# A change to a kernel

A Trainium2 kernel in raw Bass. Each change is traced through the code before it is run; then its result is given, and at the end why.

## The inputs

From the reference program:

~~~python
D_MODEL = 2048
BATCH = 1
SEQ = 256
DEPTH = 1
HEAD_DIM = 128
A_HEADS = 8
A_WIDTH = A_HEADS * HEAD_DIM
IDX_HEADS = 16
IDX_DIM = 64
TOPK_MAX = 256
B_HEADS = 4
B_WIDTH = B_HEADS * 2 * HEAD_DIM
Q_BLOCK = 128
ROPE_THETA = 10000.0
NORM_EPS = 1e-6
SUBLN_EPS = 1e-5
SPLIT_SIZES = (
    A_WIDTH, A_WIDTH, A_WIDTH, A_WIDTH,
    IDX_HEADS * IDX_DIM, IDX_DIM, IDX_HEADS,
    B_WIDTH, B_WIDTH, B_WIDTH, B_WIDTH,
    D_MODEL, D_MODEL,
)
IN_COLS = sum(SPLIT_SIZES)
kernel_name = 'hybrid_dsa_diffattn_gated_merge'
_drawn_inputs = setup_inputs
def setup_inputs(seed: int = 0) -> dict:
    key = jax.random.key(seed)
    ks = jax.random.split(key, 16)
    f32 = jnp.float32
    x = jax.random.normal(ks[0], (BATCH, SEQ, D_MODEL), f32)
    positions = jnp.broadcast_to(jnp.arange(SEQ, dtype=jnp.int32), (BATCH, SEQ))
    norm_gain = 1.0 + 0.02 * jax.random.normal(ks[1], (DEPTH, D_MODEL), f32)
    w_in = jax.random.normal(ks[2], (DEPTH, D_MODEL, IN_COLS), f32) * D_MODEL ** -0.5
    a_q_gain = 1.0 + 0.02 * jax.random.normal(ks[3], (DEPTH, HEAD_DIM), f32)
    a_k_gain = 1.0 + 0.02 * jax.random.normal(ks[4], (DEPTH, HEAD_DIM), f32)
    b_q_gain = 1.0 + 0.02 * jax.random.normal(ks[5], (DEPTH, HEAD_DIM), f32)
    b_k_gain = 1.0 + 0.02 * jax.random.normal(ks[6], (DEPTH, HEAD_DIM), f32)
    lambda_q1 = 0.1 * jax.random.normal(ks[7], (DEPTH, HEAD_DIM), f32)
    lambda_k1 = 0.1 * jax.random.normal(ks[8], (DEPTH, HEAD_DIM), f32)
    lambda_q2 = 0.1 * jax.random.normal(ks[9], (DEPTH, HEAD_DIM), f32)
    lambda_k2 = 0.1 * jax.random.normal(ks[10], (DEPTH, HEAD_DIM), f32)
    b_subln_gain = 1.0 + 0.02 * jax.random.normal(ks[11], (DEPTH, 2 * HEAD_DIM), f32)
    w_o_a = jax.random.normal(ks[12], (DEPTH, A_WIDTH, D_MODEL), f32) * A_WIDTH ** -0.5
    w_o_b = jax.random.normal(ks[13], (DEPTH, B_WIDTH, D_MODEL), f32) * B_WIDTH ** -0.5
    w_out = jax.random.normal(ks[14], (DEPTH, D_MODEL, D_MODEL), f32) * D_MODEL ** -0.5
    return {'x': x, 'positions': positions, 'norm_gain': norm_gain, 'w_in': w_in,
            'a_q_gain': a_q_gain, 'a_k_gain': a_k_gain, 'b_q_gain': b_q_gain, 'b_k_gain': b_k_gain,
            'lambda_q1': lambda_q1, 'lambda_k1': lambda_k1, 'lambda_q2': lambda_q2, 'lambda_k2': lambda_k2,
            'b_subln_gain': b_subln_gain, 'w_o_a': w_o_a, 'w_o_b': w_o_b, 'w_out': w_out}
def setup_inputs(seed=0):
    import zlib
    import numpy as np
    out = dict(_drawn_inputs(seed))
    spreads = {}
    factors = {'norm_gain': 4.18,
     'a_q_gain': 8.0,
     'a_k_gain': 8.0,
     'b_q_gain': 8.0,
     'b_k_gain': 8.0,
     'lambda_k1': 57.728,
     'lambda_q2': 7.039,
     'lambda_k2': 4.773,
     'b_subln_gain': 27.199,
     'lambda_q1': 8.0}
    for name, (base, spread) in spreads.items():
        noise = np.random.default_rng([zlib.crc32(name.encode()), seed]).standard_normal(out[name].shape)
        drawn = base * np.exp(spread * noise) if base else spread * noise
        out[name] = __import__('jax').numpy.asarray(drawn.astype(out[name].dtype))
    for name, factor in factors.items():
        out[name] = (out[name] * factor).astype(out[name].dtype)
    return out
~~~

## The kernel

This version passes the check below. Parts that the changes do not touch are left out, as marked.

~~~python
from contextlib import ExitStack
import concourse.bass as bass
from concourse import mybir
from concourse.alu_op_type import AluOpType as ALU
ACT = mybir.ActivationFunctionType
F32 = mybir.dt.float32
F32R = mybir.dt.float32r
I32 = mybir.dt.int32
P = 128
D = 2048
S = 256
RT = S // P
KT = D // P
HD = 128
IDX_HEADS, IDX_DIM = 16, 64
TOPK = S // 4
A_HEADS, B_HEADS = 8, 4
NORM_EPS, SUBLN_EPS = 1e-6, 1e-5
LAMBDA_INIT = 0.2
SCALE = HD ** -0.5
IDX_SCALE = IDX_HEADS ** -0.5 * IDX_DIM ** -0.5
CW = 512
X_CUTS = (0, 256, 512, 1024, 1536, 2048)
CK = 8
RING = 4
WARM_A, WARM_B = 6, 2
KIWI = IDX_DIM + IDX_HEADS
A_W = A_HEADS * HD
COL = {}
# ... lines 30 to 34 left out
IN_COLS = _at
C_QI, C_QK, C_V, C_G, C_M = 0, 2, 10, 14, 18
C_O = 26
U_O = C_O * CK
U_W = U_O + 8 * 4
U_END = U_W + 4 * CK
C_INDEX = 11
U_TOPK = 15 * CK
U_A = 16 * CK
U_B = U_A + 4 * A_HEADS
U_OGT = U_B + 8 * B_HEADS
U_KIWI = 16
NEG = -1.0e30
MARK = -3.0e38
# ... lines 49 to 51 left out
ROUND = 12582912.0
PI_BELOW = 3.1415925
HALF_PI = 1.5707963267948966
def build_layer(nc, x, positions, inv_freq, norm_gain, w_in, a_q_gain, a_k_gain, b_q_gain, b_k_gain,
# ... lines 56 to 58 left out
    with ExitStack() as ctx:
        place = [-(-nc.sbuf_base // 64) * 64]
        def sb(name, shape, dt=F32, at=None):
            size = 4
            for n in shape[1:]:
                size *= n
            offset = place[0] if at is None else at
            if at is None:
                place[0] += -(-size // 64) * 64
                assert place[0] <= nc.sbuf_usable_end, (name, place[0])
            return nc.alloc_sbuf_tensor_at(name, shape, dt, offset=offset)
        def sem(name):
            return ctx.enter_context(nc.semaphore(name))
        raw = sb("raw", [P, RING, 2, CW])
        hi = sb("hi", [P, RING, 2, CW], F32R)
        lo = sb("lo", [P, RING, 2, CW], F32R)
        hT_hi = sb("hT_hi", [P, KT, S], F32R)
        hT_lo = sb("hT_lo", [P, KT, S], F32R)
        qk_at = place[0]
        qkT = sb("qkT", [P, 5 * 8, S])
        ogT_hi = sb("ogT_hi", [P, KT, S], F32R, at=qk_at)
        ogT_lo = sb("ogT_lo", [P, KT, S], F32R, at=qk_at + 4 * KT * S)
        QI, QA, KA, QB, KB = 0, 8, 16, 24, 32
        v = sb("v", [P, RT, 2 * A_W])
        g = sb("g", [P, RT, 2 * A_W])
        m_at = place[0]
        m = sb("m", [P, RT, 2 * D])
        xr = m[:, 0, :].rearrange("p (r d) -> p r d", r=RT)
        kiwi_raw = m[:, 1, 0:KT * KIWI].rearrange("p (k n) -> p k n", k=KT)
        kiwi_hi = sb("kiwi_hi", [P, KT, KIWI], F32R, at=m_at + 4 * (2 * D + KT * KIWI))
        kiwi_lo = sb("kiwi_lo", [P, KT, KIWI], F32R, at=m_at + 4 * (2 * D + 2 * KT * KIWI))
        ident = sb("ident", [P, P])
        stage = sb("stage", [P, RT, CW])
        roped = sb("roped", [P, RT, CW])
        swapped = sb("swapped", [P, RT, CW])
        QB_COLS = 3 * P
        work_flat = [stage[:, :, :].rearrange("p r n -> p (r n)"),
                     roped[:, :, :].rearrange("p r n -> p (r n)"),
                     swapped[:, :, :].rearrange("p r n -> p (r n)")]
        masked = [work_flat[0][:, i * QB_COLS:(i + 1) * QB_COLS] for i in range(2)]
        probs = [work_flat[1][:, i * QB_COLS:(i + 1) * QB_COLS] for i in range(2)]
        probsT = [work_flat[2][:, i * QB_COLS:(i + 1) * QB_COLS] for i in range(2)]
        rel = masked
        score = sb("score", [P, QB_COLS])
        bias_a = sb("bias_a", [P, QB_COLS])
        bias_b = sb("bias_b", [P, QB_COLS])
        kiT = sb("kiT", [P, S])
        w_idx = sb("w_idx", [P, RT, IDX_HEADS])
        sub_gain = sb("sub_gain", [P, 2 * HD])
        gain_rows = sb("gain_rows", [KT, P])
        gainT = sb("gainT", [P, KT])
        top8 = sb("top8", [P, 2, 8])
        pos_i = sb("pos_i", [P, RT], I32)
        pos_f = sb("pos_f", [P, RT])
        half = sb("half", [P, 8])
        small = sb("small", [P, 96])
        ss_x, ms_x, rstd = small[:, 0:2], small[:, 2:4], small[:, 4:6]
        ss_h, ms_h, r_h = small[:, 8:16], small[:, 16:24], small[:, 24:32]
        lam_s, lam_e, neg_lam = small[:, 32:34], small[:, 34:36], small[:, 36:37]
# ... lines 118 to 126 left out
        def phases(n):
            return v1[:, 64 + 128 * n:192 + 128 * n]
# ... lines 129 to 137 left out
        ps = ctx.enter_context(nc.psum_tensor("ps", [P, 8, CW], F32))
        T0, S0 = 4, 6
        x_landed = [sem(f"x_landed_{i}") for i in range(len(X_CUTS) - 1)]
        consts_landed = sem("consts_landed")
# ... lines 142 to 149 left out
        hi_ready, lo_ready, unit_done = sem("hi_ready"), sem("lo_ready"), sem("unit_done")
        kiwi_hi_ready, kiwi_lo_ready, kiwi_done = sem("kiwi_hi_ready"), sem("kiwi_lo_ready"), sem("kiwi_done")
        chunk_out, tail_out = sem("chunk_out"), sem("tail_out")
        split_T, split_hi, split_lo = sem("split_T"), sem("split_hi"), sem("split_lo")
        gainT_psum, gainT_ready = sem("gainT_psum"), sem("gainT_ready")
        reduced, sin_ready = sem("reduced"), sem("sin_ready")
        lam_exps = sem("lam_exps")
        x_squares, rstd_ready = sem("x_squares"), sem("rstd_ready")
        h_squares, r_h_ready, rope_done = sem("h_squares"), sem("r_h_ready"), sem("rope_done")
        qk_transposed, qkT_ready = sem("qk_transposed"), sem("qkT_ready")
        kiwi_out, ki_roped, ki_transposed, kiT_ready = (sem("kiwi_out"), sem("ki_roped"),
                                                        sem("ki_transposed"), sem("kiT_ready"))
        idx_scores, idx_relu, idx_added = sem("idx_scores"), sem("idx_relu"), sem("idx_added")
        scores, neg_max_ready, probs_ready = sem("scores"), sem("neg_max_ready"), sem("probs_ready")
        probsT_psum, probsT_ready, heads_psum, og_ready = (sem("probsT_psum"), sem("probsT_ready"),
                                                           sem("heads_psum"), sem("og_ready"))
        mixed = sem("mixed")
        o_squares, r_o_ready = sem("o_squares"), sem("r_o_ready")
        gates_ready = sem("gates_ready")
        merged = sem("merged")
        last_rows = sem("last_rows")
        dve_wrote, act_wrote = sem("dve_wrote"), sem("act_wrote")
        block = ctx.enter_context(nc.Block())
        @block.sync
        def _(sp):
            def load_x(j):
                at = slice(X_CUTS[j], X_CUTS[j + 1])
                sp.dma_start(xr[:, :, at], x_rows[:, :, at]).then_inc(x_landed[j], 16)
            def load(slot, u, weights, k0, col):
                if not isinstance(u, int) or u >= RING:
                    sp.wait_ge(lo_ready, u - (RING - 1))
                src = weights[0][k0 * P:(k0 + 2) * P, bass.ds(col, CW)].rearrange("(k p) n -> p k n", p=P)
                sp.dma_start(raw[:, slot], src).then_inc(raw_landed[slot], 16)
            def load_chunk(c, col):
                for i in range(CK):
                    load(i % RING, c * CK + i, w_in, 2 * i, col)
            for i in range(CK):
# ... lines 187 to 190 left out
                if i == 4:
                    sp.dma_start(pos_i[:, :], positions[0].rearrange("(r p) -> p r", p=P),
                                  allow_slow_non_contiguous=True).then_inc(consts_landed, 16)
                    sp.dma_start(freq, inv_freq[0].partition_broadcast(P)).then_inc(consts_landed, 16)
                    for j, row in enumerate((a_q_gain, a_k_gain, b_q_gain, b_k_gain)):
# ... lines 196 to 234 left out
        def _(pool):
            nc.gpsimd.memset(ident[:, :], 0.0).then_inc(pool_wrote, 1)
            nc.gpsimd.memset(bias_b[:, :], 0.0).then_inc(pool_wrote, 1)
            nc.gpsimd.memset(half[:, :], -0.5).then_inc(pool_wrote, 1)
# ... lines 239 to 246 left out
            wrote = [3]
            def root(out, mean, total, n, width, eps):
                nc.gpsimd.tensor_scalar(mean, total, 1.0 / n, eps, ALU.mult, ALU.add).then_inc(pool_wrote, 1)
                wrote[0] = wrote[0] + 1
                pool.wait_ge(pool_wrote, wrote[0])
                return nc.gpsimd.tensor_tensor(out, mean, half[:, 0:width], ALU.pow)
            pool.wait_ge(x_squares, 1)
            root(rstd, ms_x, ss_x, D, RT, NORM_EPS).then_inc(rstd_ready, 1)
            for n in range(8):
                pool.wait_ge(h_squares, n + 1)
                root(r_h, ms_h, ss_h, HD, 8, NORM_EPS).then_inc(r_h_ready, 1)
            for h in range(B_HEADS):
                pool.wait_ge(o_squares, h + 1)
                root(r_o, ms_o, ss_o, 2 * HD, RT, SUBLN_EPS).then_inc(r_o_ready, 1)
        @block.tensor
        def _(pe):
            mm = nc.tensor.matmul
            def unit(u, slot, k0, s_hi, s_lo, bank, first, last, rows_done=None):
# ... lines 265 to 282 left out
                for j, r in order:
                    a_hi = s_hi[:, k0 + j, r * P:(r + 1) * P]
                    a_lo = s_lo[:, k0 + j, r * P:(r + 1) * P]
                    o = ps[:, bank + r, :]
                    mm(o, a_hi, hi[:, slot, j], start=first and j == 0, stop=False)
                    mm(o, a_hi, lo[:, slot, j], start=False, stop=False)
                    ins = mm(o, a_lo, hi[:, slot, j], start=False, stop=last and j == 1)
                    if rows_done is not None and j == 1 and r == 0:
                        ins.then_inc(rows_done, 1)
                ins.then_inc(unit_done, 1)
            def w_in_unit(c, i, parity):
                if isinstance(c, int) and c == 0:
                    pe.wait_ge(split_lo, i + 1)
                if i == 0 and (not isinstance(c, int) or c >= 2):
                    pe.wait_ge(chunk_out, c - 1)
                unit(c * CK + i, i % RING, 2 * i, hT_hi, hT_lo, 2 * parity, i == 0, i == CK - 1)
            def transpose_roped(n):
                pe.wait_ge(rope_done, n + 1)
                if not isinstance(n, int) or n > 0:
                    pe.wait_ge(qkT_ready, n)
                for b in range(4):
                    for r in range(RT):
                        o = ps[:, T0 + b // 2, (b % 2) * S + r * P:(b % 2) * S + (r + 1) * P]
                        ins = nc.tensor.transpose(o, roped[:, r, b * P:(b + 1) * P], ident[:, :])
                ins.then_inc(qk_transposed, 1)
            def transpose_step(rows, bank):
                for b in range(2):
                    for r in range(RT):
                        o = ps[:, bank, b * S + r * P:b * S + (r + 1) * P]
                        ins = nc.tensor.transpose(o, rows(b, r), ident[:, :])
                ins.then_inc(split_T, 1)
            def warm_up(count):
                for _ in range(count):
                    mm(ps[:, S0 + 1, 0:P], ident[:, :], ident[:, :], start=True, stop=True)
            pe.wait_ge(ident_ready, 1)
            warm_up(WARM_A)
            pe.wait_ge(gain_landed, 16)
            nc.tensor.transpose(ps[:, 0, 0:KT], gain_rows[:, :], ident[0:KT, 0:KT]).then_inc(gainT_psum, 1)
            def transpose_x(n):
                if 256 * n in X_CUTS:
                    pe.wait_ge(x_landed[X_CUTS.index(256 * n)], 16)
                if n >= 4:
                    pe.wait_ge(split_lo, n - 3)
                transpose_step(lambda b, r: xr[:, r, (2 * n + b) * P:(2 * n + b + 1) * P], 4 + n % 4)
            transpose_x(0)
            transpose_x(1)
            warm_up(WARM_B)
            pe.wait_ge(gainT_ready, 1)
            for i in range(CK):
                if i in (1, 2, 3):
                    transpose_x(2 * i)
                    transpose_x(2 * i + 1)
                w_in_unit(0, i, 0)
            for i in range(CK):
                if i == 6:
                    pe.wait_ge(split_lo, 8)
                    transpose_roped(0)
                w_in_unit(1, i, 1)
            for c in (2, 3):
                for i in range(CK):
                    if c == 2 and i == 2:
                        pe.wait_ge(kiwi_lo_ready, 1)
                        for k in range(KT):
                            for r in range(RT):
                                a_hi, a_lo = hT_hi[:, k, r * P:(r + 1) * P], hT_lo[:, k, r * P:(r + 1) * P]
                                o = ps[:, S0 + r, 0:KIWI]
                                mm(o, a_hi, kiwi_hi[:, k], start=k == 0, stop=False)
                                mm(o, a_hi, kiwi_lo[:, k], start=False, stop=False)
                                ins = mm(o, a_lo, kiwi_hi[:, k], start=False, stop=k == KT - 1)
                        ins.then_inc(kiwi_done, 1)
                    if c == 3 and i == 0:
                        pe.wait_ge(ki_roped, 1)
                        for r in range(RT):
                            ins = nc.tensor.transpose(ps[:, S0, r * P:(r + 1) * P], kr[:, r, :], ident[:, :])
                        ins.then_inc(ki_transposed, 1)
                    if i == 6:
                        transpose_roped(c - 1)
                    w_in_unit(c, i, c % 2)
            with pe.Fori(0, 3) as pair:
                for parity in range(2):
                    c = pair * 2 + (4 + parity)
                    for i in range(CK):
                        if i == 6:
                            transpose_roped(c - 1)
                        w_in_unit(c, i, parity)
            def index_scores(h):
                if h < 2:
                    pe.wait_ge(kiT_ready, 1)
                    pe.wait_ge(qkT_ready, 2)
                else:
                    pe.wait_ge(idx_relu, h - 1)
                a = (h % 2) * IDX_DIM
                q = qkT[a:a + IDX_DIM, QI + h // 2, :]
                k = kiT[a:a + IDX_DIM, :]
                o = ps[:, S0 + h % 2, :]
                mm(o[:, 0:P], q[:, 0:P], k[:, 0:P], start=True, stop=True)
                mm(o[:, P:P + S], q[:, P:S], k[:, :], start=True, stop=True).then_inc(idx_scores, 1)
            def qk_scores(q_block, k_block, bank):
                o = ps[:, bank, :]
                mm(o[:, 0:P], qkT[:, q_block, 0:P], qkT[:, k_block, 0:P], start=True, stop=True)
                mm(o[:, P:P + S], qkT[:, q_block, P:S], qkT[:, k_block, :],
                   start=True, stop=True).then_inc(scores, 1)
            def transpose_probs(src, head):
                for b in range(3):
                    ins = nc.tensor.transpose(ps[:, T0 + head % 2, b * P:(b + 1) * P],
                                              src[:, b * P:(b + 1) * P], ident[:, :])
                ins.then_inc(probsT_psum, 1)
            def weighted_values(pT, bank, col, width):
                o = ps[:, bank, :]
                mm(o[:, 0:width], pT[:, 0:P], v[:, 0, col:col + width], start=True, stop=True)
                mm(o[:, width:2 * width], pT[:, P:2 * P], v[:, 0, col:col + width], start=True, stop=False)
                mm(o[:, width:2 * width], pT[:, 2 * P:3 * P], v[:, 1, col:col + width],
                   start=False, stop=True).then_inc(heads_psum, 1)
            for c in range(10, C_O):
                for i in range(CK):
# ... lines 398 to 402 left out
                    if U_A <= u < U_B:
                        h, step = divmod(u - U_A, 4)
                        if step == 0:
                            if h < 2:
                                pe.wait_ge(idx_relu, IDX_HEADS)
                                pe.wait_ge(qkT_ready, 10)
                            else:
                                pe.wait_ge(og_ready, h - 1)
                            qk_scores(QA + h, KA + h, S0 + h % 2)
# ... lines 412 to 436 left out
            def merged_step(t):
                if t % 2 == 0:
                    pe.wait_ge(merged, t // 2 + 1)
                pe.wait_ge(split_lo, 16 + t - 1)
                transpose_step(lambda b, r: stage[:, r, (2 * (t % 2) + b) * P:(2 * (t % 2) + b + 1) * P],
                               T0 + t % 2)
# ... lines 443 to 467 left out
        def _(act):
            activation = nc.scalar.activation
            act.dma_start(gain_rows[:, :], norm_gain[0].rearrange("(k p) -> k p", p=P)).then_inc(gain_landed, 16)
            def split_hi_step(t, dst, k0, bank):
                act.wait_ge(split_T, t + 1)
                activation(dst[:, bass.ds(k0, 2), :], ps[:, bank, :].rearrange("p (k s) -> p k s", k=2),
                           ACT.Copy).then_inc(split_hi, 1)
            act.wait_ge(gainT_psum, 1)
            activation(gainT[:, :], ps[:, 0, 0:KT], ACT.Copy).then_inc(gainT_ready, 1)
            act.wait_ge(gainT_ready, 1)
            def x_hi(t):
                act.wait_ge(split_T, t + 1)
                for b in range(2):
                    k = 2 * t + b
                    ins = activation(hT_hi[:, k, :], ps[:, 4 + t % 4, b * S:(b + 1) * S], ACT.Copy,
                                     scale=gainT[:, k:k + 1])
                ins.then_inc(split_hi, 1)
            def make_hi(u, slot, turn):
                act.wait_ge(raw_landed[slot], turn * 16 + 16)
                if not isinstance(u, int) or u >= RING:
                    act.wait_ge(unit_done, u - (RING - 1))
                activation(hi[:, slot], raw[:, slot], ACT.Copy).then_inc(hi_ready, 1)
            def make_hi_ahead(c, i):
                make_hi(c * CK + (i + RING), i % RING, c * 2 + (i // RING + 1))
            def chunk_to(c, dst, func=ACT.Copy):
                parity = c[1] if isinstance(c, tuple) else c % 2
                c = c[0] if isinstance(c, tuple) else c
                act.wait_ge(unit_done, c * CK + CK)
                for r in range(RT):
                    ins = activation(dst(r), ps[:, 2 * parity + r, :], func, scale=rstd[:, r:r + 1])
                ins.then_inc(chunk_out, 1)
            def qk_chunk(n, parity, norm, first=False):
                if not first:
                    act.wait_ge(rope_done, n)
                chunk_to((n, parity), lambda r: stage[:, r, :])
                if norm:
                    act.wait_ge(chunk_out, n + 1)
                    for r in range(RT):
                        for h in range(4):
                            at = slice(h * HD, (h + 1) * HD)
                            j = 4 * r + h
                            ins = activation(swapped[:, r, at], stage[:, r, at], ACT.Square,
                                             accum_out=ss_h[:, j:j + 1])
                    ins.then_inc(h_squares, 1)
            def qkT_out(n):
                act.wait_ge(qk_transposed, n + 1)
                activation(qkT[:, bass.ds(n * 4, 4), :],
                           ps[:, T0:T0 + 2, :].rearrange("p a (b s) -> p (a b) s", b=2),
                           ACT.Copy).then_inc(qkT_ready, 1)
            for u in range(CK):
                x_hi(u)
                make_hi(u, u % RING, u // RING)
            for i in range(4, CK):
                if i < 6:
                    r = i - 4
                    junk = qkT[:, 8 * r:8 * r + 8, :].rearrange("p a b -> p (a b)")
                    ins = activation(junk, xr[:, r, :], ACT.Square, accum_out=ss_x[:, r:r + 1])
                    if r == RT - 1:
                        ins.then_inc(x_squares, 1)
                if i == 6:
                    act.wait_ge(reduced, 1)
                    activation(sin_t, red4, ACT.Sin).then_inc(sin_ready, 1)
                    activation(cos_t, absr, ACT.Sin, scale=-1.0, bias=HALF_PI).then_inc(sin_ready, 1)
                make_hi_ahead(0, i)
            for i in range(CK):
                if i == 0:
                    act.wait_ge(rstd_ready, 1)
                    qk_chunk(0, 0, norm=False, first=True)
                if i == 7:
                    act.wait_ge(kiwi_landed, 32)
                    activation(kiwi_hi[:, :, :], kiwi_raw, ACT.Copy).then_inc(kiwi_hi_ready, 1)
                if i == 7:
                    qkT_out(0)
                make_hi_ahead(1, i)
            for c in (2, 3):
                for i in range(CK):
                    if i == 0:
                        qk_chunk(c - 1, (c - 1) % 2, norm=c == 3)
                    if c == 2 and i == 3:
                        act.wait_ge(kiwi_done, 1)
                        for r in range(RT):
                            ins = activation(kst[:, r, :], ps[:, S0 + r, 0:KIWI], ACT.Copy, scale=rstd[:, r:r + 1])
                        ins.then_inc(kiwi_out, 1)
                    if c == 3 and i == 1:
                        act.wait_ge(ki_transposed, 1)
                        activation(kiT[:, :], ps[:, S0, 0:S], ACT.Copy).then_inc(kiT_ready, 1)
                    if i == 7:
                        qkT_out(c - 1)
                    make_hi_ahead(c, i)
            with act.Fori(0, 3) as pair:
                for parity in range(2):
                    c = pair * 2 + (4 + parity)
                    for i in range(CK):
                        if i == 0:
                            qk_chunk(c - 1, 1 - parity, norm=True)
                        if i == 7:
                            qkT_out(c - 1)
                        make_hi_ahead(c, i)
            def exps(tile, buf, n):
                act.wait_ge(neg_max_ready, tile + 1)
                for t, at in enumerate((slice(0, P), slice(P, QB_COLS))):
                    j = 2 * n + t
                    ins = activation(probs[buf][:, at], masked[buf][:, at], ACT.Exp, scale=SCALE,
                                     bias=neg_max[:, j:j + 1], accum_out=sum_p[:, j:j + 1])
                ins.then_inc(probs_ready, 1)
            def probsT_out(head, buf):
                act.wait_ge(probsT_psum, head + 1)
                activation(probsT[buf], ps[:, T0 + buf, 0:QB_COLS], ACT.Copy).then_inc(probsT_ready, 1)
            for c in range(10, C_O):
                for i in range(CK):
                    u = c * CK + i
                    if i == 0:
                        if c == 10:
                            qk_chunk(9, 1, norm=True)
                        elif c <= C_G:
                            at = (c - 1 - C_V) * CW
                            chunk_to(c - 1, lambda r: v[:, r, at:at + CW])
                        elif c <= C_M:
                            at = (c - 1 - C_G) * CW
                            chunk_to(c - 1, lambda r: g[:, r, at:at + CW], ACT.Silu)
# ... lines 588 to 593 left out
                    if C_INDEX <= c < C_INDEX + 4 and i % 2 == 0:
                        h = 4 * (c - C_INDEX) + i // 2
                        act.wait_ge(idx_scores, h + 1)
                        if h >= 2:
                            act.wait_ge(idx_added, h - 1)
                        else:
                            act.wait_ge(rope_done, 10)
                        activation(rel[h % 2], ps[:, S0 + h % 2, 0:QB_COLS], ACT.Relu).then_inc(idx_relu, 1)
                    if U_A <= u < U_B:
                        h, step = divmod(u - U_A, 4)
# ... lines 604 to 607 left out
                    if U_B <= u < U_OGT:
# ... lines 609 to 616 left out
                        if step == 5:
                            act.wait_ge(heads_psum, A_HEADS + h + 1)
                            for t in range(RT):
                                ins = activation(masked[t][:, 0:2 * HD], ps[:, S0, t * 2 * HD:(t + 1) * 2 * HD],
                                                 ACT.Square, scale=inv_p[:, t:t + 1], accum_out=ss_o[:, t:t + 1])
                            ins.then_inc(o_squares, 1)
                    if u >= U_OGT and i % 2 == 0:
                        n = (u - U_OGT) // 2
                        split_hi_step(8 + n, ogT_hi, 2 * n, T0 + n % 2)
                        if n >= 1 and n <= 6:
                            act.wait_ge(chunk_out, C_M + n)
                            part = m[:, :, (n - 1) * CW:n * CW]
                            activation(part, part, ACT.Sigmoid).then_inc(gates_ready, 1)
                    make_hi_ahead(c, i)
            def merged_hi(t):
                split_hi_step(16 + t, hT_hi, 2 * t, T0 + t % 2)
# ... lines 633 to 641 left out
        def _(dve):
            tt, stt, ts = nc.vector.tensor_tensor, nc.vector.scalar_tensor_tensor, nc.vector.tensor_scalar
            wrote = [0]
            def mark(ins):
                ins.then_inc(dve_wrote, 1)
                wrote[0] = wrote[0] + 1
            def settle():
                dve.wait_ge(dve_wrote, wrote[0])
            def split_lo_step(t, dst, src_hi, k0, bank):
                dve.wait_ge(split_hi, t + 1)
                tt(dst[:, bass.ds(k0, 2), :], ps[:, bank, :].rearrange("p (k s) -> p k s", k=2),
                   src_hi[:, bass.ds(k0, 2), :].bitcast(F32), ALU.subtract).then_inc(split_lo, 1)
            def reduce_phases():
                dve.wait_ge(consts_landed, 11 * 16)
# ... lines 656 to 676 left out
            def make_tables():
# ... lines 678 to 681 left out
                for r in range(RT):
                    c_r, s_r, ns_r = (t[:, r * 64:(r + 1) * 64] for t in (cos_t, sin_t, nsin_t))
                    for b in range(2):
# ... lines 685 to 690 left out
                        mark(nc.vector.tensor_copy(tab_si[:, r, b * 32:b * 32 + 32],
                                                   (ns_r if b == 0 else s_r)[:, 0:64:2]))
                mark(ts(sub_gain[:, :], sub_gain[:, :], 1.0 - LAMBDA_INIT, None, ALU.mult))
            def x_lo(t):
                dve.wait_ge(split_hi, t + 1)
                for b in range(2):
                    k = 2 * t + b
                    ins = stt(hT_lo[:, k, :], ps[:, 4 + t % 4, b * S:(b + 1) * S], gainT[:, k:k + 1],
                              hT_hi[:, k, :].bitcast(F32), ALU.mult, ALU.subtract)
                ins.then_inc(split_lo, 1)
            def make_lo(u, slot):
                dve.wait_ge(hi_ready, u + 1)
                tt(lo[:, slot], raw[:, slot], hi[:, slot].bitcast(F32), ALU.subtract).then_inc(lo_ready, 1)
            def make_lo_ahead(c, i):
                make_lo(c * CK + (i + RING), i % RING)
            def heads_view(t, r, hh, dd):
                return t[:, r, :].rearrange("p (h d) -> p h d", d=dd)
            def rope(n, width, cos_of, sin_of, step):
                heads, hw = CW // width, width // 2
                views = [t[:, :, :].rearrange("p r (h d) -> p r h d", d=width) for t in (stage, roped, swapped)]
                src, cos_out, sin_out = views
                if step == 0:
                    if not isinstance(n, int) or n > 0:
                        dve.wait_ge(qk_transposed, n)
                    for r in range(RT):
                        c_tab = cos_of(r).unsqueeze(1).to_broadcast([P, heads, width])
                        mark(tt(cos_out[:, r], src[:, r], c_tab, ALU.mult))
                        for b in range(2):
                            half_b, other = slice(b * hw, (b + 1) * hw), slice((1 - b) * hw, (2 - b) * hw)
                            s_tab = sin_of(r)[:, half_b].unsqueeze(1).to_broadcast([P, heads, hw])
                            mark(tt(sin_out[:, r, :, half_b], src[:, r, :, other], s_tab, ALU.mult))
                else:
                    settle()
                    tt(roped[:, :, :], roped[:, :, :], swapped[:, :, :], ALU.add).then_inc(rope_done, 1)
            def norm_rope(n, i_tab, step):
                if step == 0:
                    dve.wait_ge(r_h_ready, n - 1)
                    src = stage[:, :, :].rearrange("p r (h d) -> p (r h) d", d=HD)
                    mark(tt(src, src, r_h.unsqueeze(2).to_broadcast([P, 8, HD]), ALU.mult))
                elif step == 1:
                    settle()
                    rope(n, HD, lambda r: tab_c[:, bass.ds(i_tab, 1), r, :].squeeze(1),
                         lambda r: tab_s[:, bass.ds(i_tab, 1), r, :].squeeze(1), 0)
                else:
                    rope(n, HD, None, None, 1)
            def index_rope(n, step):
                if step == 0:
                    dve.wait_ge(chunk_out, n + 1)
                    settle()
                if step < 2:
                    rope(n, IDX_DIM, lambda r: tab_ci[:, r, :], lambda r: tab_si[:, r, :], step)
            for u in range(CK):
                x_lo(u)
                make_lo(u, u % RING)
            for i in range(4, CK):
                if i == 5:
                    reduce_phases()
                if i == 7:
                    make_tables()
                make_lo_ahead(0, i)
            for i in range(CK):
                if i == 7:
                    dve.wait_ge(kiwi_hi_ready, 1)
                    tt(kiwi_lo[:, :, :], kiwi_raw, kiwi_hi[:, :, :].bitcast(F32), ALU.subtract).then_inc(kiwi_lo_ready, 1)
                if 1 <= i <= 2:
                    index_rope(0, i - 1)
                make_lo_ahead(1, i)
            for c in (2, 3):
                for i in range(CK):
                    if 1 <= i <= 3:
                        if c == 2:
                            index_rope(1, i - 1)
                        else:
                            norm_rope(2, 0, i - 1)
                    if c == 2 and i == 5:
                        dve.wait_ge(kiwi_out, 1)
                        mark(tt(k_cos, kst[:, :, 0:IDX_DIM], tab_ci, ALU.mult))
                        for b in range(2):
                            half_b, other = slice(b * 32, b * 32 + 32), slice(32 - b * 32, 64 - b * 32)
                            mark(tt(k_swap[:, :, half_b], kst[:, :, other], tab_si[:, :, half_b], ALU.mult))
                        mark(ts(w_idx[:, :, :], kst[:, :, IDX_DIM:KIWI], IDX_SCALE, None, ALU.mult))
                        settle()
                        for b in range(2):
                            ins = tt(kr[:, :, b * IDX_DIM:(b + 1) * IDX_DIM], k_cos, k_swap, ALU.add)
                        ins.then_inc(ki_roped, 1)
                    make_lo_ahead(c, i)
# ... lines 777 to 787 left out
            def masked_max(buf, bank, bias, n, tile):
                dve.wait_ge(scores, tile + 1)
                for t, at in enumerate((slice(0, P), slice(P, QB_COLS))):
                    j = 2 * n + t
                    mark(nc.vector.tensor_tensor_reduce(
                        out=masked[buf][:, at], in0=ps[:, bank, at], in1=bias[:, at], scale=1.0, scalar=MARK,
                        op0=ALU.add, op1=ALU.max, accum_out=max_s[:, j:j + 1]))
                settle()
                ts(neg_max[:, 2 * n:2 * n + 2], max_s[:, 2 * n:2 * n + 2], -SCALE, None,
                   ALU.mult).then_inc(neg_max_ready, 1)
            def topk_round():
                tiles = (slice(0, P), slice(P, QB_COLS))
                settle()
                for t, at in enumerate(tiles):
                    mark(nc.vector.max(top8[:, t], score[:, at]))
                settle()
                for t, at in enumerate(tiles):
                    mark(nc.vector.match_replace(score[:, at], top8[:, t], score[:, at], MARK))
# ... lines 806 to 886 left out
            def add_residual(u, n):
                dve.wait_ge(unit_done, u)
                if n == 0:
                    dve.wait_ge(res_landed, 16)
                part = g[:, :, n * CW:(n + 1) * CW]
                bank = 2 * (n % 2)
                tt(part, ps[:, bank:bank + 2, :], part, ALU.add).then_inc(tail_out, 1)
            for u in range(U_O, U_END):
                n, step = divmod(u - U_O, 8)
                if n < 4 and step == 4:
# ... lines 897 to 900 left out
                    part = m[:, :, n * CW:(n + 1) * CW]
                    tt(part, ps[:, 0:2, :], part, ALU.mult).then_inc(tail_out, 1)
                if 1 <= n <= 4 and step == 0:
                    dve.wait_ge(unit_done, u)
                    a_part, b_part = (m[:, :, b * D + (n - 1) * CW:b * D + n * CW] for b in range(2))
                    tt(b_part, ps[:, 2:4, :], b_part, ALU.mult).then_inc(tail_out, 1)
                    dve.wait_ge(tail_out, 2 * n)
                    if n >= 2:
                        dve.wait_ge(split_T, 16 + 2 * (n - 1))
                    tt(stage[:, :, :], a_part, b_part, ALU.add).then_inc(merged, 1)
                if 1 <= n <= 4 and step in (2, 3):
                    t = 2 * (n - 1) + step - 2
# ... lines 913 to 917 left out
            for r in range(RT):
# ... lines 919 to 922 left out
                part = g[:, r, 3 * CW:4 * CW]
                tt(part, ps[:, 2 + r, :], part, ALU.add).then_inc(tail_out, 1)
_INS = ["x", "positions", "inv_freq", "norm_gain", "w_in", "a_q_gain", "a_k_gain", "b_q_gain", "b_k_gain",
        "lambda_q1", "lambda_k1", "lambda_q2", "lambda_k2", "b_subln_gain", "w_o_a", "w_o_b", "w_out"]
def kernel(**inputs):
# ... lines 928 to 935 left out
    for name in _INS:
        a = freqs if name == "inv_freq" else _np.ascontiguousarray(inputs[name])
        arrays[f"in_{name}"] = a
        args.append(nc.dram_tensor(f"in_{name}", a.shape, _mybir.dt.from_np(a.dtype), kind="ExternalInput").ap())
    args.append(nc.dram_tensor("out_0", (1, S, D), _mybir.dt.from_np(_np.dtype("float32")),
# ... lines 941 to 944 left out
~~~

## The check

Each version is built for the chip and then run in the instruction-level simulator with its race detector on. The run must end, and the outputs must be finite and agree with the reference within bounds. A version can fail by a data race, a semaphore race, a deadlock, NaN or inf, wrong values, a read of memory that it has not written, or a refusal by the build. The simulator fills memory that was never written with NaN and refuses most reads of bytes that still belong to an earlier tile.

## Change 1, to the kernel above

~~~diff
--- before.py
+++ after.py
@@ -78,7 +78,7 @@
         qkT = sb("qkT", [P, 5 * 8, S])
         ogT_hi = sb("ogT_hi", [P, KT, S], F32R, at=qk_at)
         ogT_lo = sb("ogT_lo", [P, KT, S], F32R, at=qk_at + 4 * KT * S)
-        QI, QA, KA, QB, KB = 0, 8, 16, 24, 32
+        QA, KA, QB, KB = 8, 16, 24, 32
         v = sb("v", [P, RT, 2 * A_W])
         g = sb("g", [P, RT, 2 * A_W])
         m_at = place[0]
@@ -87,6 +87,10 @@
         kiwi_raw = m[:, 1, 0:KT * KIWI].rearrange("p (k n) -> p k n", k=KT)
         kiwi_hi = sb("kiwi_hi", [P, KT, KIWI], F32R, at=m_at + 4 * (2 * D + KT * KIWI))
         kiwi_lo = sb("kiwi_lo", [P, KT, KIWI], F32R, at=m_at + 4 * (2 * D + 2 * KT * KIWI))
+        IDX_CHUNK = CW // IDX_DIM
+        q_twice = m[:, 0, 0:2 * RT * CW].rearrange("p (r h b d) -> p r h b d", r=RT, h=IDX_CHUNK, b=2)
+        q_stack = [sb("q_stack_0", [P, IDX_CHUNK, S], F32R, at=qk_at),
+                   sb("q_stack_1", [P, IDX_CHUNK, S], F32R, at=m_at + 4 * 2 * RT * CW)]
         ident = sb("ident", [P, P])
         stage = sb("stage", [P, RT, CW])
         roped = sb("roped", [P, RT, CW])
@@ -102,7 +106,8 @@
         score = sb("score", [P, QB_COLS])
         bias_a = sb("bias_a", [P, QB_COLS])
         bias_b = sb("bias_b", [P, QB_COLS])
-        kiT = sb("kiT", [P, S])
+        kiT_hi = sb("kiT_hi", [P, S], F32R)
+        kiT_lo = sb("kiT_lo", [P, S], F32R)
         w_idx = sb("w_idx", [P, RT, IDX_HEADS])
         sub_gain = sb("sub_gain", [P, 2 * HD])
         gain_rows = sb("gain_rows", [KT, P])
@@ -159,6 +164,7 @@
         qk_transposed, qkT_ready = sem("qk_transposed"), sem("qkT_ready")
         kiwi_out, ki_roped, ki_transposed, kiT_ready = (sem("kiwi_out"), sem("ki_roped"),
                                                         sem("ki_transposed"), sem("kiT_ready"))
+        q_stack_hi, kiT_hi_ready = sem("q_stack_hi"), sem("kiT_hi_ready")
         idx_scores, idx_relu, idx_added = sem("idx_scores"), sem("idx_relu"), sem("idx_added")
         scores, neg_max_ready, probs_ready = sem("scores"), sem("neg_max_ready"), sem("probs_ready")
         probsT_psum, probsT_ready, heads_psum, og_ready = (sem("probsT_psum"), sem("probsT_ready"),
@@ -305,6 +311,15 @@
                         o = ps[:, T0 + b // 2, (b % 2) * S + r * P:(b % 2) * S + (r + 1) * P]
                         ins = nc.tensor.transpose(o, roped[:, r, b * P:(b + 1) * P], ident[:, :])
                 ins.then_inc(qk_transposed, 1)
+            def transpose_index(n):
+                pe.wait_ge(rope_done, n + 1)
+                if n > 0:
+                    pe.wait_ge(qkT_ready, n)
+                for h in range(IDX_CHUNK):
+                    for r in range(RT):
+                        o = ps[:, T0 + h // 2, (h % 2) * S + r * P:(h % 2) * S + (r + 1) * P]
+                        ins = nc.tensor.transpose(o, q_twice[:, r, h].rearrange("p b d -> p (b d)"), ident[:, :])
+                ins.then_inc(qk_transposed, 1)
             def transpose_step(rows, bank):
                 for b in range(2):
                     for r in range(RT):
@@ -336,12 +351,13 @@
             for i in range(CK):
                 if i == 6:
                     pe.wait_ge(split_lo, 8)
-                    transpose_roped(0)
+                    transpose_index(0)
                 w_in_unit(1, i, 1)
             for c in (2, 3):
                 for i in range(CK):
                     if c == 2 and i == 2:
                         pe.wait_ge(kiwi_lo_ready, 1)
+                        pe.wait_ge(qkT_ready, 1)
                         for k in range(KT):
                             for r in range(RT):
                                 a_hi, a_lo = hT_hi[:, k, r * P:(r + 1) * P], hT_lo[:, k, r * P:(r + 1) * P]
@@ -350,13 +366,18 @@
                                 mm(o, a_hi, kiwi_lo[:, k], start=False, stop=False)
                                 ins = mm(o, a_lo, kiwi_hi[:, k], start=False, stop=k == KT - 1)
                         ins.then_inc(kiwi_done, 1)
-                    if c == 3 and i == 0:
+                    if c == 3 and i == 2:
                         pe.wait_ge(ki_roped, 1)
+                        pe.wait_ge(qkT_ready, 2)
                         for r in range(RT):
                             ins = nc.tensor.transpose(ps[:, S0, r * P:(r + 1) * P], kr[:, r, :], ident[:, :])
                         ins.then_inc(ki_transposed, 1)
-                    if i == 6:
-                        transpose_roped(c - 1)
+                    if i == 6 and c == 2:
+                        pe.wait_ge(kiwi_out, 1)
+                        transpose_index(1)
+                    if i == 6 and c == 3:
+                        pe.wait_ge(kiT_ready, 1)
+                        transpose_roped(2)
                     w_in_unit(c, i, c % 2)
             with pe.Fori(0, 3) as pair:
                 for parity in range(2):
@@ -371,12 +392,13 @@
                     pe.wait_ge(qkT_ready, 2)
                 else:
                     pe.wait_ge(idx_relu, h - 1)
-                a = (h % 2) * IDX_DIM
-                q = qkT[a:a + IDX_DIM, QI + h // 2, :]
-                k = kiT[a:a + IDX_DIM, :]
+                q = q_stack[h // IDX_CHUNK][:, h % IDX_CHUNK, :]
                 o = ps[:, S0 + h % 2, :]
-                mm(o[:, 0:P], q[:, 0:P], k[:, 0:P], start=True, stop=True)
-                mm(o[:, P:P + S], q[:, P:S], k[:, :], start=True, stop=True).then_inc(idx_scores, 1)
+                for rows, keys, cols in ((slice(0, P), slice(0, P), slice(0, P)),
+                                         (slice(P, S), slice(0, S), slice(P, P + S))):
+                    mm(o[:, cols], q[:, rows], kiT_hi[:, keys], start=True, stop=False)
+                    ins = mm(o[:, cols], q[:, rows], kiT_lo[:, keys], start=False, stop=True)
+                ins.then_inc(idx_scores, 1)
             def qk_scores(q_block, k_block, bank):
                 o = ps[:, bank, :]
                 mm(o[:, 0:P], qkT[:, q_block, 0:P], qkT[:, k_block, 0:P], start=True, stop=True)
@@ -514,6 +536,12 @@
                 activation(qkT[:, bass.ds(n * 4, 4), :],
                            ps[:, T0:T0 + 2, :].rearrange("p a (b s) -> p (a b) s", b=2),
                            ACT.Copy).then_inc(qkT_ready, 1)
+            def q_stack_out(n):
+                act.wait_ge(qk_transposed, n + 1)
+                for b in range(2):
+                    activation(q_stack[n][:, 4 * b:4 * b + 4, :],
+                               ps[:, T0 + 2 * b:T0 + 2 * b + 2, :].rearrange("p a (h s) -> p (a h) s", h=2),
+                               ACT.Copy).then_inc(q_stack_hi, 1)
             for u in range(CK):
                 x_hi(u)
                 make_hi(u, u % RING, u // RING)
@@ -537,7 +565,7 @@
                     act.wait_ge(kiwi_landed, 32)
                     activation(kiwi_hi[:, :, :], kiwi_raw, ACT.Copy).then_inc(kiwi_hi_ready, 1)
                 if i == 7:
-                    qkT_out(0)
+                    q_stack_out(0)
                 make_hi_ahead(1, i)
             for c in (2, 3):
                 for i in range(CK):
@@ -548,11 +576,14 @@
                         for r in range(RT):
                             ins = activation(kst[:, r, :], ps[:, S0 + r, 0:KIWI], ACT.Copy, scale=rstd[:, r:r + 1])
                         ins.then_inc(kiwi_out, 1)
-                    if c == 3 and i == 1:
+                    if c == 3 and i == 3:
                         act.wait_ge(ki_transposed, 1)
-                        activation(kiT[:, :], ps[:, S0, 0:S], ACT.Copy).then_inc(kiT_ready, 1)
+                        activation(kiT_hi[:, :], ps[:, S0, 0:S], ACT.Copy).then_inc(kiT_hi_ready, 1)
                     if i == 7:
-                        qkT_out(c - 1)
+                        if c == 2:
+                            q_stack_out(1)
+                        else:
+                            qkT_out(2)
                     make_hi_ahead(c, i)
             with act.Fori(0, 3) as pair:
                 for parity in range(2):
@@ -719,9 +750,17 @@
                             half_b, other = slice(b * hw, (b + 1) * hw), slice((1 - b) * hw, (2 - b) * hw)
                             s_tab = sin_of(r)[:, half_b].unsqueeze(1).to_broadcast([P, heads, hw])
                             mark(tt(sin_out[:, r, :, half_b], src[:, r, :, other], s_tab, ALU.mult))
-                else:
+                elif width == HD:
                     settle()
                     tt(roped[:, :, :], roped[:, :, :], swapped[:, :, :], ALU.add).then_inc(rope_done, 1)
+                else:
+                    if n == 0:
+                        dve.wait_ge(x_squares, 1)
+                    settle()
+                    for b in range(2):
+                        for r in range(RT):
+                            ins = tt(q_twice[:, r, :, b, :], cos_out[:, r], sin_out[:, r], ALU.add)
+                    ins.then_inc(rope_done, 1)
             def norm_rope(n, i_tab, step):
                 if step == 0:
                     dve.wait_ge(r_h_ready, n - 1)
@@ -739,6 +778,13 @@
                     settle()
                 if step < 2:
                     rope(n, IDX_DIM, lambda r: tab_ci[:, r, :], lambda r: tab_si[:, r, :], step)
+            def q_stack_lo(n, b):
+                dve.wait_ge(q_stack_hi, 2 * n + b + 1)
+                part = q_stack[n][IDX_DIM:P, 4 * b:4 * b + 4, :]
+                ins = tt(part, ps[IDX_DIM:P, T0 + 2 * b:T0 + 2 * b + 2, :].rearrange("p a (h s) -> p (a h) s", h=2),
+                         part.bitcast(F32), ALU.subtract)
+                if b == 1:
+                    ins.then_inc(qkT_ready, 1)
             for u in range(CK):
                 x_lo(u)
                 make_lo(u, u % RING)
@@ -754,9 +800,20 @@
                     tt(kiwi_lo[:, :, :], kiwi_raw, kiwi_hi[:, :, :].bitcast(F32), ALU.subtract).then_inc(kiwi_lo_ready, 1)
                 if 1 <= i <= 2:
                     index_rope(0, i - 1)
+                if i == 7:
+                    q_stack_lo(0, 0)
                 make_lo_ahead(1, i)
             for c in (2, 3):
                 for i in range(CK):
+                    if c == 2 and i == 0:
+                        q_stack_lo(0, 1)
+                    if c == 2 and i == 7:
+                        q_stack_lo(1, 0)
+                    if c == 3 and i == 0:
+                        q_stack_lo(1, 1)
+                    if c == 3 and i == 4:
+                        dve.wait_ge(kiT_hi_ready, 1)
+                        tt(kiT_lo[:, :], ps[:, S0, 0:S], kiT_hi[:, :].bitcast(F32), ALU.subtract).then_inc(kiT_ready, 1)
                     if 1 <= i <= 3:
                         if c == 2:
                             index_rope(1, i - 1)
~~~

### Trace

1. The hunks in order.
 - `QI` is dropped.
 - `q_twice` is 2048 floats of `m[:, 0]`. `q_stack_0` is at `qk_at` and `q_stack_1` at `m_at + 8192`, 8192 bytes each.
 - `kiT` becomes `kiT_hi` and `kiT_lo`, both F32R. New semaphores are `q_stack_hi` and `kiT_hi_ready`.
 - PE: `transpose_index` uses banks 4..7. The waits around kiwi and the `kr` transposes change, and those transposes move to c=3, i=2. `index_scores` becomes four F32R matmuls.
 - ACT: `q_stack_out` replaces `qkT_out` for n=0,1. `kiT_hi` is written at c=3, i=3.
 - DVE: a new final rope step into `q_twice`, `q_stack_lo`, and `kiT_lo` at c=3, i=4.

2. Space. Growth is 1024 bytes, close enough to the top to add up.
 raw/hi/lo 49152, hT 32768, qkT 40960, v and g 32768, m 32768: 188416. ident 512 and three work tiles 12288: 201216. score and two biases 4608: 205824. kiT pair 2048: 207872. The small tiles (w_idx 128, sub_gain 1024, gain_rows 512, gainT 64, top8 64, pos_i 64, pos_f 64, half 64, small 384) are 2368: 210240.
 The Trainium skill's SBUF page gives about 208 KiB usable, so about 2,600 bytes are left. `nc.sbuf_base` and any `sb` call in the omitted lines are not visible; the printed sum fits.

3. Overlays in `m`. `q_twice` covers floats 0..2047 of row 0 and `q_stack_1` floats 2048..4095, both inside `xr`. kiwi_raw, kiwi_hi and kiwi_lo take 3*1280 floats of row 1, so they are disjoint.
 Can `q_twice` be written while `xr` is read? PE reads end before `split_T` 8. ACT waits on that before `split_hi` 8, and DVE waits on that in `x_lo(7)`. ACT's squares end before `x_squares`, and `if n == 0: dve.wait_ge(x_squares, 1)` precedes the write. Closed.
 `q_stack_1` is written by ACT, which itself waited on `split_T` and for `rstd_ready`, which follows its squares. `m` gets gate values only from chunks after `C_M`, while index scores belong to chunks 11..14. The `kst`, `kr` and table placements are left out.

4. Overlay at `qk_at`. `q_stack_0` covers qkT blocks 0..7. The junk square outputs covered 0..15, ended by `x_squares` and ordered to ACT by `rstd_ready`. `qkT_out(2)` starts at block 8, so it does not touch `q_stack_0`. `ogT_hi` covers it only around `U_OGT`, after the index work.

5. The rope step. For width 64, `cos_out[:, r]` is [P,8,64], as is `q_twice[:, r, :, b, :]`. Four adds fill r=0,1 and b=0,1, and `settle()` orders them after the products. The last add carries `rope_done`; VectorE is strict FIFO.
 Does n=1 overwrite `q_twice` under PE? `dve.wait_ge(qk_transposed, n)` in step 0 asks for 1, set after `transpose_index(0)`. Closed. ACT rewrites `stage` and `swapped` only after `rope_done`.

6. Transposes for n=0. For h=0 the bank is 4, cols 0..255; h=3 is bank 5, cols 256..511; h=7 is bank 7, cols 256..511. The operand `q_twice[:, r, h]` as (b d) is 128 adjacent floats, so output rows 0..63 and 64..127 hold the same q. Banks 4..7 last held x steps 4..7, and `pe.wait_ge(split_lo, 8)` closes those reads.

7. Readout. ACT b=0 reads banks 4,5 into heads 0..3 and raises `q_stack_hi` to 1; b=1 reads 6,7 and raises it to 2. DVE `q_stack_lo(0, 0)` waits for 1, then touches banks 4,5 while ACT is at 6,7: no shared bank. `q_stack_lo(0, 1)` waits for 2. For n=1 the values are 3 and 4. The (a h) s view puts head 4b+2a+h at bank T0+2b+a, matching the transposes.
 Operands: output and SBUF input start at partition 64, the other input is PSUM partition 64. Only one tensor input is PSUM. Output and in1 coincide exactly, so the in-place subtract is elementwise, and a PSUM input excludes a 2-port mode.

8. Is reuse of banks 6,7 by kiwi ordered? At c=2, i=2 PE waits for `qkT_ready` 1, carried by DVE after its reads of 6,7, which follow both ACT reads. kiwi then writes 6,7, and ACT copies to `kst` and raises `kiwi_out`. `transpose_index(1)` waits for `kiwi_out` 1 and `qkT_ready` 1. The `kr` transposes in bank 6 wait for `qkT_ready` 2. `kiT_hi` reads, then `kiT_lo` after `kiT_hi_ready`; `index_scores` waits for `kiT_ready`. Every reuse is closed.

9. `qkT_ready` now has two incrementing engines. Can increments cross? DVE gives 1 and 2. ACT's third follows `qk_transposed` 3, which follows PE's wait for `qkT_ready` 2 in `transpose_roped(2)`. The order is forced; the later target of 10 still matches n=0..9.

10. Deadlock trace.
 - c=1: PE at i=6 transposes after DVE's i=2 add. ACT and DVE at i=7 meet kiwi_hi, then `q_stack_hi` 1; ACT orders both that way. Unit 19's hi needs `unit_done` 16, and PE's units 14 and 15 were prepared at i=2 and i=3.
 - c=2: DVE clears `q_stack_lo(0, 1)` at i=0, so PE passes i=2 before unit 18. ACT reaches its `kiwi_done` wait at i=3 after preparing unit 22, which needed `unit_done` 19, met by unit 18.
 - c=2, i=6: PE needs `rope_done` 2 from DVE i=2 and `kiwi_out` from ACT i=3; then ACT and DVE i=7 proceed.
 - c=3: DVE i=0 gives `qkT_ready` 2. PE i=2 transposes `kr`; ACT i=3 makes `kiT_hi`, DVE i=4 `kiT_lo`, PE i=6 waits for `kiT_ready`. ACT i=2 needs `unit_done` 27, unit 26 lying after the transposes; DVE i=1..3 need only `r_h_ready` and `qk_transposed` 2. No cycle.

11. Values. `kr` gets the same sum in both 64-column halves, so transposed k is duplicated too. The contraction over 128 rows gives q_hi·k_hi + q_lo·k_hi, then `kiT_lo` adds q_hi·k_lo + q_lo·k_lo: the whole product. Head h uses stack h//8, slot h%8, matching chunks 0 and 1.
 Flags: cols 0..127 start and finish, then cols 128..383 start. The second `start=True` clears bits of a finished group, data untouched, as the Trainium skill's PSUM page states. Both matmul operands are F32R written by ACT and DVE as F32R.
 Could rounding flip a top-64 choice? The split keeps a high part and a rounded remainder, the scheme that already produces the projections; a flip needs a near tie.

12. Weighing. No fault was found. The riskiest access is `transpose_index` borrowing banks 6,7, closed by `pe.wait_ge(qkT_ready, 1)`, `pe.wait_ge(kiwi_out, 1)` and `pe.wait_ge(qkT_ready, 2)`. What remains open is hidden placements in row 0 of `m`, the margin of about 2,600 bytes, and near-tie selection. The forecast is that the version passes.

Verdict before the run: it passes the check (chance of passing: 84 in 100).

### Result

The version passed the check.

## Why change 1 passed

A near version failed with a data race:

~~~text
PsumBankConflict: PSUM bank conflict (core 0): PE WRITE(ps) and the earlier Activation READ(ps) both use PSUM bank 6, partitions 0-31, and nothing orders them: the earlier instruction is Activation instruction #46 and engine PE is only synchronized with Activation instructions through #44.
Prior Instruction I-4663 : ACT Activation out=[dt.float32r@q_stack_0_62_set+1024:[[2048, 128], [1, 1024]]] in=[dt.float32@ps_set+3072:[[4096, 128], [1, 1024]], 0, 1, 0] func=ActivationFunctionType.Copy  update:S[q_stack_hi]++1
[cut]
~~~

From that version to this one:

~~~diff
--- before.py
+++ after.py
@@ -358,4 +358,5 @@
                     if c == 2 and i == 2:
                         pe.wait_ge(kiwi_lo_ready, 1)
+                        pe.wait_ge(qkT_ready, 1)
                         for k in range(KT):
                             for r in range(RT):
~~~

It could most easily have broken where the wider index transposes borrow banks 6 and 7. `transpose_index` fills banks 4 to 7; at `c == 2 and i == 2` the kiwi matmuls write `ps[:, S0 + r, 0:KIWI]`, banks 6 and 7. The line that keeps this right is `pe.wait_ge(qkT_ready, 1)`. DVE raises that count on the `b == 1` subtract of `q_stack_lo`, which reads banks 6 and 7 after `q_stack_hi` reaches 2, so both ACT copies and the DVE reads precede the PE write.

The near version lacks only that line. Its message names Activation #46, `q_stack_0` at +1024 from `ps` at +3072: the second copy, starting at bank 6. PE was ordered only through #44. That is likely `kiwi_hi`, which `kiwi_lo_ready` covers and which stands just before the two copies on ACT. The PE writer is unnamed in what is printed, likely the first kiwi matmul.

The rule is in the message and the Trainium skill's PSUM page: accesses by two engines to one bank and quadrant must be ordered. On a chip this could raise an error or corrupt data (not run).

The trace in hindsight. The forecast was right. Step 8 decided it: it names `qkT_ready` 1, "carried by DVE after its reads of 6,7", which is the line the near version lacks. One sentence in step 10 is false: "DVE i=1..3 need only `r_h_ready` and `qk_transposed` 2". The interleaved `make_lo_ahead(3, i)` also waits for `hi_ready` 30, 31 and 32; ACT supplies these after its `kiT_hi` copy at the latest, so no cycle arises. Step 3's "only from chunks after `C_M`" is off by one: the wait for `chunk_out` at `C_M + n` before part `n - 1` of `m` shows that chunk `C_M` itself is the first gate chunk, which is still after chunk 14. Step 3's statement on later writes to `m` and step 2's fit rest partly on left-out lines. The pass settles, for the checker, the space, the hidden placements and the near-tie selection on the tested inputs.

To carry over. When a change widens a PSUM readout into banks that another matmul group already uses, check that the next PE write waits on a semaphore covering the last read of every borrowed bank by both ACT and DVE.
